# A change to a kernel

A Trainium2 kernel in raw Bass. Each change is traced through the code before it is run; then its result is given, and at the end why.

## The inputs

From the reference program:

~~~python
D_MODEL = 1024
BATCH = 1
SEQ = 256
DEPTH = 2
N_CONV_LAYERS = DEPTH // 2
N_MLA_LAYERS = DEPTH - N_CONV_LAYERS
CONV_WIDTH = 3
V_HEAD_DIM = 128
N_HEADS = D_MODEL // V_HEAD_DIM
QK_NOPE_DIM = 128
QK_ROPE_DIM = 64
KV_LORA_RANK = D_MODEL // 4
Q_LORA_RANK = 3 * D_MODEL // 8
D_FF = -(-8 * D_MODEL // (3 * 256)) * 256
ROPE_THETA = 10000.0
RMS_EPS = 1e-6
Q_BLOCK = 128
DEPTH_2 = 1
CHUNK = 64
LEFT_CHUNKS = 8
A_HEADS = 8
A_HEAD_DIM = 64
A_WIDTH = A_HEADS * A_HEAD_DIM
REL_CLIP = 128
B_HEADS = 4
B_HEAD_DIM = 128
B_WIDTH = B_HEADS * B_HEAD_DIM
CONV_K = 4
PEER_HEADS = 8
N_KEYS = 128
N_EXPERTS = N_KEYS * N_KEYS
PEER_TOPK = 16
D_KEY = 256
PEER_BLOCK = 128
EPS = 1e-6
IN_SIZES = [A_WIDTH, A_WIDTH, A_WIDTH, 2 * B_WIDTH, B_WIDTH, B_WIDTH, B_HEADS, B_HEADS, D_MODEL, D_MODEL]
IN_COLS = sum(IN_SIZES)
_drawn_inputs = setup_inputs
def setup_inputs(seed=0):
    out = dict(first_inputs(seed))
    for name, value in second_inputs(seed + 1).items():
        if name != "x":
            out[name + "_2"] = value
    return out
def setup_inputs(seed=0):
    import zlib
    import numpy as np
    out = dict(_drawn_inputs(seed))
    spreads = {}
    factors = {'conv_ffn_norm_g': 5.12,
     'kv_norm_g': 8.0,
     'kv_latent_norm_g': 8.0,
     'mla_norm_g': 8.0,
     'mla_q_norm_g': 8.0,
     'mla_ffn_norm_g': 5.635,
     'b_ada_2': 3.042,
     'norm1_g_2': 8.0,
     'conv_b_2': 200.0,
     'b_igate_2': 64.0,
     'rel_bias_2': 8.0,
     'mlstm_norm_g_2': 29.341,
     'norm2_g_2': 21.28,
     'final_g_2': 21.281}
    for name, (base, spread) in spreads.items():
        noise = np.random.default_rng([zlib.crc32(name.encode()), seed]).standard_normal(out[name].shape)
        drawn = base * np.exp(spread * noise) if base else spread * noise
        out[name] = __import__('jax').numpy.asarray(drawn.astype(out[name].dtype))
    for name, factor in factors.items():
        out[name] = (out[name] * factor).astype(out[name].dtype)
    return out
~~~

## The kernel

This version passes the check below. Parts that the changes do not touch are left out, as marked.

~~~python
from contextlib import ExitStack
import numpy as np
import concourse.bass as bass
from concourse import mybir
ALU = mybir.AluOpType
ACT = mybir.ActivationFunctionType
F32 = mybir.dt.float32
F32R = mybir.dt.float32r
U32 = mybir.dt.uint32
I32 = mybir.dt.int32
AX = mybir.AxisListType.X
P = 128
T = 256
TB = T // P
D = 1024
DC = D // P
FF = 2816
FT = FF // P
HEADS = 8
NOPE, ROPE = 128, 64
KVR, QR = 256, 384
KC, QC = KVR // P, QR // P
EPS = 1e-6
MLA_SCALE = float(NOPE + ROPE) ** -0.5
CW = 3
CK = 4
AH, AHD = 8, 64
BH, BD = 4, 128
# ... lines 29 to 37 left out
STAGES = [("conv_in", 3 * DC), ("conv_out", DC), ("ffn1", 3 * FT), ("latent", 7), ("uq", 6), ("ukv", 4),
          ("attn_out", DC), ("ffn2", 3 * FT), ("proj", 45), ("branch", DC), ("mix_out", DC),
          ("peer_q", 2 * PH), ("peer", 2 * NK)]
FIRST = {}
BLOCKS = 0
for _name, _count in STAGES:
    FIRST[_name] = BLOCKS
    BLOCKS += _count
NORMS = [("conv", DC, 1), ("ffn1", DC, 1), ("mla", DC, 2), ("qlat", QC, 1), ("kvlat", KC, 1), ("ffn2", DC, 1),
         ("final", DC, 0), ("mix", DC, 1), ("peer", DC, 1), ("final2", DC, 0)]
NORM_NO = {n: i for i, (n, _, _) in enumerate(NORMS)}
GAIN = {}
GAINS = 0
for _name, _count in [("conv", DC), ("ffn1", DC), ("kv", DC), ("mla", DC), ("kvlat", KC), ("qlat", QC), ("ffn2", DC),
# ... lines 52 to 56 left out
def block_no(const, trip=None, per_trip=1):
    return (const, trip, per_trip)
def number(block):
    const, trip, per_trip = block
    return const if trip is None else const + trip * (RING * per_trip)
def lap(block):
    const, trip, per_trip = block
    return const // RING if trip is None else const // RING + trip * per_trip
def after(block, k):
    return (block[0] + k,) + block[1:]
def wait(eng, sem, value):
    if isinstance(value, int) and value <= 0:
        return
    eng.wait_ge(sem, value)
CONST = {}
CONSTS = 0
for _name, _count in [("ident", P), ("iota", P), ("mask", 3 * P), ("ones", P), ("upto", P), ("past0", P + 1),
# ... lines 74 to 76 left out
def build(nc, stream, ada, gains, consts, positions, x_in, band_bias, gate_bias, sub_keys, out):
    with ExitStack() as ctx:
        place = [(nc.sbuf_base + 63) // 64 * 64]
        def sem(name):
            return ctx.enter_context(nc.semaphore(name))
        def sb(name, shape, dt=F32):
            t = nc.alloc_sbuf_tensor_at(name, shape, dt, offset=place[0])
            place[0] += (int(np.prod(shape[1:])) * 4 + 31) // 32 * 32
            assert place[0] <= nc.sbuf_usable_end, (name, place[0])
            return t
        h = sb("h", [P, DC, T])
        xh = sb("xh", [P, DC, T], F32R)
        xl = sb("xl", [P, DC, T], F32R)
        raw = sb("raw", [P, RING, 1024])
        wh = sb("wh", [P, RING, 1024], F32R)
        wl = sb("wl", [P, RING, 1024], F32R)
        gv = sb("gv", [P, GAINS])
        mod = sb("mod", [P, 6 * DC])
        modg = sb("modg", [P, 2, DC])
# ... lines 96 to 103 stand in the diff
        w32 = sb("w32", [P, T])
        ph = sb("ph", [P, RING, T], F32R)
        pl = sb("pl", [P, RING, T], F32R)
        arena = (place[0] + 63) // 64 * 64
# ... lines 108 to 112 left out
        yh = sb("yh", [P, DC, T], F32R)
        yl = sb("yl", [P, DC, T], F32R)
        sq = sb("sq", [P, DC, T])
# ... lines 116 to 138 left out
        qn = sb("qn", [P, HEADS, T])
        qpe = sb("qpe", [P, 2, 2, T])
        kn = sb("kn", [P, HEADS, T])
        vm = sb("vm", [P, TB, HEADS, NOPE])
# ... lines 143 to 163 left out
        bias = sb("bias", [P, AH, 3 * P])
# ... lines 165 to 181 left out
        wk = ctx.enter_context(nc.psum_tensor("wk", [P, 4, 512], F32))
        acc = ctx.enter_context(nc.psum_tensor("acc", [P, 4, 512], F32))
        def acc_tile(j):
            return acc[:, j // 2, (j % 2) * T:(j % 2 + 1) * T]
        raw_in = [sem(f"raw_in{i}") for i in range(RING)]
# ... lines 187 to 198 stand in the diff
        gate_copied = sem("gate_copied")
        gated = sem("gated")
        conved = sem("conved")
        conved_hi = sem("conved_hi")
        conved_lo = sem("conved_lo")
        res_add = sem("res_add")
# ... lines 205 to 221 left out
        mixed_lo = sem("mixed_lo")
# ... lines 223 to 253 left out
        branch_lo = sem("branch_lo")
# ... lines 255 to 273 left out
        def const(name):
            a, b = CONST[name]
            return cst[:, a:b]
        def gain(name, k=0):
            return gv[:, GAIN[name] + k:GAIN[name] + k + 1]
        def squares_before(name):
            return sum(n for _, n, _ in NORMS[:NORM_NO[name]])
        def scaled_before(name):
            return sum(n * max(k, 1) for _, n, k in NORMS[:NORM_NO[name]])
        def normed_before(name):
            return sum(n * k for _, n, k in NORMS[:NORM_NO[name]])
        added = {name: i * DC for i, name in enumerate(["conv_out", "ffn1", "attn_out", "ffn2", "mix_out", "peer"])}
# ... lines 286 to 294 stand in the diff
                for k in range(RING):
                    sp.wait_ge(lo_ready, i * RING + (k - RING + 1))
                    sp.dma_start(raw[:, k], stream[bass.ds(i * RING + k, 1)].rearrange("a p n -> (a p) n")
                                 ).then_inc(raw_in[k], 16)
            for n in range(BLOCKS // RING * RING, BLOCKS):
                sp.wait_ge(lo_ready, n - RING + 1)
                sp.dma_start(raw[:, n % RING], stream[n]).then_inc(raw_in[n % RING], 16)
            sp.wait_ge(scaled, scaled_before("final2") + DC)
            sp.dma_start(out, sq[:]).then_inc(out_sent, 16)
            sp.wait_ge(out_sent, 16)
        @block.gpsimd
        def _(pool):
            pool.wait_ge(csilu_ready, 1)
# ... lines 308 to 313 stand in the diff
                part, k = divmod(n, DC)
                pool.wait_ge(ada_in[n % 2], (n // 2 + 1) * 16)
                if k == 0:
# ... lines 317 to 330 stand in the diff
            pool.dma_start(sk[:], sub_keys).then_inc(band_in, 16)
            pool.dma_start(gbias[:], gate_bias).then_inc(band_in, 16)
        @block.tensor
        def _(pe):
            def three(out_ap, a_hi, a_lo, b_hi, b_lo, start, stop, skip=False):
                pe.matmul(out_ap, a_hi, b_hi, start=start, stop=False, skip_group_check=skip)
                pe.matmul(out_ap, a_hi, b_lo, start=False, stop=False, skip_group_check=skip)
                return pe.matmul(out_ap, a_lo, b_hi, start=False, stop=stop, skip_group_check=skip)
            def ready(blk):
                pe.wait_ge(lo_ready, number(blk) + 1)
            def piece(w, blk, lo, hi):
                return w[:, blk[0] % RING, lo:hi]
            def features(blk, bank, ah, al, first_wait=None):
                ready(blk)
                for c in range(DC):
                    if first_wait is not None:
                        pe.wait_ge(normed, first_wait + c + 1)
                    mm = three(wk[:, bank, 0:T], piece(wh, blk, c * P, c * P + P), piece(wl, blk, c * P, c * P + P),
                               ah[:, c], al[:, c], c == 0, c == DC - 1)
                mm.then_inc(block_used, 1)
            def tokens(blk, bank, ah, al, n, first_wait=None):
                ready(blk)
                if first_wait is not None:
                    pe.wait_ge(normed, first_wait + DC)
                for b in range(TB):
                    for c in range(DC):
# ... lines 357 to 369 stand in the diff
                wait(pe, gate_copied, c)
                features(blk, 0, xh, xl, normed_before("conv") if first else None)
                wait(pe, gated, c)
                features(after(blk, 1), 1, xh, xl)
                wait(pe, conved, c)
                features(after(blk, 2), 2, xh, xl)
# ... lines 376 to 389 stand in the diff
                def w2(blk, j, start, stop):
                    ready(blk)
                    pe.wait_ge(hid_lo, base + j + 1)
                    for o in range(DC):
                        mm = three(acc_tile(o), piece(wh, blk, o * P, o * P + P), piece(wl, blk, o * P, o * P + P),
# ... lines 395 to 401 stand in the diff
                    pe.wait_ge(silu_ready, base + j)
                    features(blk, b0, xh, xl)
                    pe.wait_ge(hid_ready, base + j)
                    features(after(blk, 1), (b0 + 1) % RING, xh, xl)
                    w2(after(blk, 2), j - 1, start, False)
                triple(1, block_no(first + 2), True)
                with pe.Fori(2, FT) as j:
                    triple(j, block_no(first - 1, j), False)
                w2(block_no(first + 3 * FT - 1), FT - 1, False, True)
            ffn("ffn1", "ffn1", 0)
            norm_sums("mla")
            base = normed_before("mla")
            for k in range(7):
                blk = block_no(FIRST["latent"] + k)
                wait(pe, lat_read, k - 2)
                if k == 0:
                    features(blk, blk[0] % RING, xh, xl, base)
                elif k < 4:
                    features(blk, blk[0] % RING, xh, xl)
                elif k == 4:
                    features(blk, blk[0] % RING, yh, yl, base + DC)
                else:
                    features(blk, blk[0] % RING, yh, yl)
            norm_sums("qlat")
            norm_sums("kvlat")
            pe.wait_ge(normed, normed_before("qlat") + QC)
            for k in range(6):
                blk = block_no(FIRST["uq"] + k)
                wait(pe, uq_read, k - 2)
                ready(blk)
                for t in range(2):
                    for c in range(QC):
                        at = (t * QC + c) * P
                        mm = three(wk[:, k % RING, t * T:(t + 1) * T], piece(wh, blk, at, at + P), piece(wl, blk, at, at + P),
                                   lath[:, KC + c], latl[:, KC + c], c == 0, c == QC - 1)
                mm.then_inc(block_used, 1)
            pe.wait_ge(normed, normed_before("kvlat") + KC)
            pe.wait_ge(uq_read, 6)
            for k in range(4):
                blk = block_no(FIRST["ukv"] + k)
# ... lines 442 to 444 left out
                if k < 2:
                    for t in range(4):
                        for c in range(KC):
                            at = c * 512 + t * P
                            mm = three(wk[:, b + t // 2, (t % 2) * T:(t % 2 + 1) * T], piece(wh, blk, at, at + P),
                                       piece(wl, blk, at, at + P), lath[:, c], latl[:, c], c == 0, c == KC - 1)
                else:
                    for t in range(TB):
                        for c in range(KC):
                            mm = three(wk[:, b + t], lath[:, c, t * P:(t + 1) * P], latl[:, c, t * P:(t + 1) * P],
                                       piece(wh, blk, c * 512, c * 512 + 512), piece(wl, blk, c * 512, c * 512 + 512),
                                       c == 0, c == KC - 1)
                mm.then_inc(block_used, 1)
            def attention(kind):
                h0 = attention_base(kind)
                def scores(i):
                    for b in range(TB):
# ... lines 462 to 465 left out
                        if kind == "latent":
                            r = 32 * (i % 4)
                            pe.matmul(bank, qn[:, i, b * P:(b + 1) * P], kn[:, i, 0:n], start=True, stop=False)
                            for s in range(2):
                                mm = pe.matmul(bank, qpe[r:r + 32, s, i // 4, b * P:(b + 1) * P], kpe[r:r + 32, s, 0:n],
                                               start=False, stop=s == 1, tile_position=(r, 0))
                        else:
                            r = AHD * (i % 2)
                            mm = pe.matmul(bank, qa[r:r + AHD, i // 2, b * P:(b + 1) * P], ka[r:r + AHD, i // 2, 0:n],
                                           start=True, stop=True)
                        mm.then_inc(scored, 1)
                def turn(i):
                    n = h0 + i
                    wait(pe, pt_ready, n - 1)
                    for b in range(TB):
                        pe.wait_ge(probs, TB * n + b + 1)
                        for k in range(b + 1):
                            at = (b + k) * P
                            mm = pe.transpose(acc[:, n % 2, at:at + P], pr[:, b, k * P:(k + 1) * P], const("ident"))
                    mm.then_inc(turned, 1)
                def mix(i):
                    n = h0 + i
                    pe.wait_ge(pt_ready, n + 1)
                    if kind == "latent":
                        wait(pe, mixed_lo, i - 1)
                        o = acc[:, 2 + n % 2, 0:T]
                        pe.matmul(o, vm[:, 0, i], pt[:, n % 2, 0:T], start=True, stop=False, skip_group_check=True)
                        pe.matmul(acc[:, 2 + n % 2, P:T], vm[:, 1, i], pt[:, n % 2, T:3 * P], start=False, stop=True,
                                  skip_group_check=True).then_inc(mixed, 1)
                    else:
                        r = AHD * (i % 2)
                        bank = 2 + (i // 2) % 2
                        wait(pe, mixed_lo, HEADS + i // 2 - 1 if i >= 4 else 0)
                        for t in range(TB):
                            mm = pe.matmul(acc[r:r + AHD, bank, t * P:T], va[:, t, i // 2, r:r + AHD],
                                           pt[:, n % 2, 2 * t * P:2 * t * P + T - t * P],
                                           start=t == 0, stop=t == 1, skip_group_check=True)
                        mm.then_inc(mixed, 1)
                count = HEADS if kind == "latent" else AH
                scores(0)
                for i in range(count):
                    if i + 1 < count:
                        scores(i + 1)
                    turn(i)
                    if i >= 1:
                        mix(i - 1)
                mix(count - 1)
# ... lines 513 to 519 stand in the diff
            for j in range(6 * DC):
                mm = pe.matmul(wk[:, 0, j:j + 1], ada_acc[:, j // DC, (j % DC) * P:(j % DC + 1) * P], const("ones")[:, 0:1],
                               start=True, stop=True)
            mm.then_inc(mod_summed, 1)
            norm_sums("mix")
            pe.wait_ge(mod_ready, 1)
            base = normed_before("mix")
            for k in range(45):
                blk = block_no(FIRST["proj"] + k)
# ... lines 529 to 533 left out
                if k == 0:
                    tokens(blk, bank, xh, xl, 2 * BH, base)
                elif 9 <= k < 17:
                    tokens(blk, bank, xh, xl, P)
                else:
                    features(blk, bank, xh, xl)
            pe.wait_ge(proj_act, 36)
            pe.wait_ge(silu2, 2 * BH)
            for i in range(BH):
                pe.wait_ge(decays, i + 1)
                for b in range(TB):
# ... lines 545 to 547 left out
                    if b == 0:
                        pe.matmul(wk[:, 0, 0:P + 1], const("upto"), rr[:, 0, 0:P + 1], start=True, stop=True)
                    else:
                        pe.matmul(wk[:, 0, 0:T + 1], const("upto"), rr[:, 1], start=True, stop=False, skip_group_check=True)
                        pe.matmul(wk[:, 0, 0:P + 1], const("ones"), rr[:, 0, 0:P + 1], start=False, stop=True,
                                  skip_group_check=True)
# ... lines 554 to 556 left out
                    for k in range(b + 1):
                        mm = pe.transpose(wk[:, 2, k * P:(k + 1) * P], sv[:, k * P:(k + 1) * P], const("ident"))
                    mm.then_inc(w_turned, 1)
                    pe.wait_ge(st_ready, unit + 1)
                    wait(pe, m_out, unit)
                    for k in range(b + 1):
                        mm = pe.matmul(wk[:, 3, 0:P], st[:, k * P:(k + 1) * P], vb[:, k, i], start=k == 0, stop=k == b)
                    mm.then_inc(m_mixed, 1)
            pe.wait_ge(m_normed, 1)
            for i in range(BH):
                wait(pe, m_gated, i - 1)
                for b in range(TB):
                    mm = pe.transpose(wk[:, 2 * (i % 2), b * P:(b + 1) * P], hb[:, b, i], const("ident"))
                mm.then_inc(m_turned, 1)
            pe.wait_ge(m_gated, BH)
            attention("band")
            pe.wait_ge(mixed_lo, HEADS + AH // 2)
            pe.wait_ge(m_lo, BH)
            for k in range(DC):
                blk = block_no(FIRST["branch"] + k)
                ready(blk)
                wait(pe, branch_sum, k - 1)
                for s in range(2):
                    for c in range(4):
                        at = (4 * s + c) * P
# ... lines 582 to 589 stand in the diff
                wait(pe, qp_ready, k - 2)
                features(blk, blk[0] % RING, xh, xl, base if k == 0 else None)
            pe.wait_ge(qp_ready, 2 * PH)
            pe.wait_ge(band_in, 48)
            for b in range(TB):
                for g in range(4):
                    n = 4 * b + g
                    wait(pe, key_read, n - 3)
                    for j in range(4):
                        mm = pe.matmul(wk[:, n % 4, j * P:(j + 1) * P], qp[:, 4 * g + j, b * P:(b + 1) * P], sk[:, 4 * g + j],
                                       start=True, stop=True)
                    mm.then_inc(key_scored, 1)
            for b in range(TB):
                pe.wait_ge(keys_ready, b + 1)
                for s in range(3):
                    mm = pe.transpose(acc[:, b, s * P:(s + 1) * P], key[:, s].rearrange("p h k -> p (h k)"), const("ident"))
                mm.then_inc(keys_turned, 1)
            def gate_group(g, par, first):
                pe.wait_ge(hot_ready, g + 1)
                wait(pe, gates_kept, g - 1 if not first else 0)
                for j in range(4):
                    mm = pe.matmul(wk[:, par, j * P:(j + 1) * P], hot[:, par, 1, j], hot[:, par, 0, j], start=True, stop=True)
                mm.then_inc(hot_used, 1)
# ... lines 613 to 617 left out
            p0 = FIRST["peer"]
            def experts_in(blk, bank):
                features(blk, bank, xh, xl)
            def experts_out(blk, i, k, start, stop):
                ready(blk)
                pe.wait_ge(w_lo, i + 1)
                for o in range(DC):
                    mm = three(acc_tile(o), piece(wh, blk, o * P, o * P + P), piece(wl, blk, o * P, o * P + P),
                               ph[:, k], pl[:, k], start and o % 2 == 0, stop, skip=True)
                mm.then_inc(block_used, 1)
# ... lines 628 to 638 left out
            norm_sums("final2")
        @block.scalar
        def _(sc_e):
            def hi(blk):
                n = number(blk)
                sc_e.wait_ge(raw_in[blk[0] % RING], (lap(blk) + 1) * 16)
                wait(sc_e, block_used, n - (RING - 1))
                nc.scalar.activation(wh[:, blk[0] % RING], raw[:, blk[0] % RING], ACT.Copy).then_inc(hi_ready, 1)
            def ahead(blk):
                if blk[1] is None and blk[0] + LEAD >= BLOCKS:
                    return
# ... lines 650 to 665 stand in the diff
                        sc_e.wait_ge(scaled, sc0 + s * n + c + 1)
                        if b is None:
                            ins = nc.scalar.activation(dst[:, off + c], sq[:, c], ACT.Copy)
                        else:
# ... lines 670 to 687 stand in the diff
                wait(sc_e, gated, c)
                nc.scalar.activation(gc[:], wk[:, 0, 0:T], ACT.Copy).then_inc(gate_copied, 1)
                ahead(after(blk, 1))
                ahead(after(blk, 2))
                sc_e.wait_ge(conved, c + 1)
                dst = yh[:, c] if isinstance(c, int) else yh[:, bass.ds(c, 1)].rearrange("p a t -> p (a t)")
                nc.scalar.activation(dst, cv[:, 2], ACT.Copy).then_inc(conved_hi, 1)
# ... lines 695 to 707 stand in the diff
                    nc.scalar.activation(sg[:], wk[:, b0, 0:T], ACT.Silu).then_inc(silu_ready, 1)
                def split_hid(j, used_before):
                    sc_e.wait_ge(hid_ready, base + j + 1)
                    sc_e.wait_ge(block_used, used_before)
                    nc.scalar.activation(hidh[:], hid[:], ACT.Copy).then_inc(hid_hi, 1)
                ahead(block_no(first))
                silu(block_no(first), 0)
                ahead(block_no(first + 1))
# ... lines 716 to 721 left out
                triple(1, block_no(first + 2))
                with sc_e.Fori(2, FT) as j:
                    triple(j, block_no(first - 1, j))
                last = block_no(first + 3 * FT - 1)
                split_hid(FT - 1, number(last))
                ahead(last)
            ffn("ffn1", "ffn1", 0, 0)
            norm("mla", h, res_add, DC, splits=[(xh, 0, None), (yh, 0, None)])
            for k in range(7):
                ahead(block_no(FIRST["latent"] + k))
            norm("qlat", lat[:, KC:], lat_read, 4, splits=[(lath, KC, None)])
            norm("kvlat", lat, splits=[(lath, 0, None)])
            for k in range(6):
                ahead(block_no(FIRST["uq"] + k))
            for k in range(4):
                ahead(block_no(FIRST["ukv"] + k))
            def attention(kind):
                h0 = attention_base(kind)
                for i in range(HEADS + 2):
                    if i < HEADS:
                        for b in range(TB):
# ... lines 743 to 745 left out
                            nc.scalar.activation(pr[:, b, 0:(b + 1) * P], sc[:, b, 0:(b + 1) * P], ACT.Exp,
                                                 bias=stat[:, 0, TB * i + b:TB * i + b + 1],
                                                 accum_out=stat[:, 1, TB * i + b:TB * i + b + 1]).then_inc(expd, 1)
                    if 1 <= i <= HEADS:
# ... lines 750 to 753 left out
                    if i >= 2:
                        j = i - 2
                        if kind == "latent":
                            sc_e.wait_ge(mixed, j + 1)
                            nc.scalar.activation(yh[:, j], acc[:, 2 + j % 2, 0:T], ACT.Copy).then_inc(mixed_hi, 1)
                        elif j % 2 == 1:
                            sc_e.wait_ge(mixed, h0 + j + 1)
# ... lines 761 to 768 stand in the diff
            for k in range(45):
                blk = block_no(FIRST["proj"] + k)
                ahead(blk)
# ... lines 772 to 778 left out
                src = wk[:, blk[0] % RING, 0:T]
                by_token = src.rearrange("p (b n) -> p b n", b=TB)
                if k < 13:
                    ins = nc.scalar.activation(vb[:, :, k - 9], by_token, ACT.Copy)
                elif k < 17:
                    ins = nc.scalar.activation(va[:, :, k - 13], by_token, ACT.Copy)
                elif k < 21:
                    ins = nc.scalar.activation(qa[:, k - 17], src, ACT.Copy)
                elif k < 25:
                    ins = nc.scalar.activation(ka[:, k - 21], src, ACT.Copy)
                elif k < 29:
                    ins = nc.scalar.activation(ob[:, k - 25], src, ACT.Sigmoid)
                else:
                    c = k - 29
                    ins = nc.scalar.activation((ga if c < DC else gb)[:, c % DC], src, ACT.Sigmoid)
                ins.then_inc(proj_act, 1)
            sc_e.wait_ge(gates_ready, 1)
            nc.scalar.activation(gw[:, :, 1], gw[:, :, 0], ACT.Exp, scale=-1.0).then_inc(gate_exp, 1)
            sc_e.wait_ge(gate_exp, 1)
            nc.scalar.activation(gw[:, :, 2], gw[:, :, 1], ACT.Ln, bias=cols[:, 3:4]).then_inc(gate_exp, 1)
            for i in range(BH):
                for b in range(TB):
# ... lines 801 to 803 left out
                    nc.scalar.activation(dm[:, 1:n + 1], dm[:, 1:n + 1], ACT.Exp, bias=ms[:, 0, unit:unit + 1]
# ... lines 805 to 810 left out
                    nc.scalar.activation(uc[:, 3, 0:P], hb[:, b, i], ACT.Square, accum_out=ms[:, 4, unit:unit + 1]
                                         ).then_inc(m_sq, 1)
            sc_e.wait_ge(m_sq, TB * BH)
            nc.scalar.activation(ms[:, 5], ms[:, 4], ACT.Sqrt, bias=cols[:, 0:1], scale=1.0 / BD).then_inc(m_root, 1)
            for i in range(BH):
                sc_e.wait_ge(m_gated, i + 1)
                nc.scalar.activation(yh[:, 4 + i], uc[:, i % 2], ACT.Copy).then_inc(m_hi, 1)
            attention("band")
            for k in range(DC):
# ... lines 820 to 828 stand in the diff
                used(blk)
                nc.scalar.activation(qp[:, k], wk[:, blk[0] % RING, 0:T], ACT.Copy).then_inc(qp_ready, 1)
            for b in range(TB):
                sc_e.wait_ge(best_sub, b + 1)
# ... lines 833 to 844 left out
            p0 = FIRST["peer"]
# ... lines 846 to 866 left out
            norm("final2", h, res_add, 5 * DC)
        @block.vector
        def _(dve):
            v = nc.vector
            done = [0]
            def chain(ins):
                done[0] += 1
                ins.then_inc(step, 1)
                dve.wait_ge(step, done[0])
            def lo(blk):
                s = blk[0] % RING
                dve.wait_ge(hi_ready, number(blk) + 1)
                v.tensor_tensor(wl[:, s], raw[:, s], wh[:, s].bitcast(F32), ALU.subtract).then_inc(lo_ready, 1)
            def ahead(blk):
                if blk[1] is None and blk[0] + LEAD >= BLOCKS:
                    return
                lo(after(blk, LEAD))
            def used(blk):
                dve.wait_ge(block_used, number(blk) + 1)
            def norm(name, src, splits=(), dst=None):
                n = NORMS[NORM_NO[name]][1]
                sc0, hi0 = scaled_before(name), normed_before(name)
# ... lines 889 to 897 stand in the diff
                        scale(dst[0], c, dst[1][:, c])
                    return
                for s, (g, th, tl, off, shift) in enumerate(splits):
                    def rest(c):
                        dve.wait_ge(normed_hi, hi0 + s * n + c + 1)
                        a, b = sq[:, c], th[:, off + c].bitcast(F32)
                        if shift is None:
                            ins = v.tensor_tensor(tl[:, off + c], a, b, ALU.subtract)
                        else:
                            ins = v.scalar_tensor_tensor(out=tl[:, off + c], in0=a, in1=b, op0=ALU.add, op1=ALU.subtract,
                                                         scalar=mod[:, shift * DC + c:shift * DC + c + 1])
                        ins.then_inc(normed, 1)
                    for c in range(n):
                        if s > 0:
                            dve.wait_ge(normed, hi0 + (s - 1) * n + c + 1)
                        scale(g, c, sq[:, c])
                        if c >= 1:
                            rest(c - 1)
                    rest(n - 1)
            def gain_of(name):
                return lambda c: gain(name, c)
            def columns(t, base=0):
                return lambda c: t[:, base + c:base + c + 1]
            v.memset(cols[:, 0:1], EPS).then_inc(set_up, 1)
            v.memset(cols[:, 1:2], float(np.pi / 2)).then_inc(set_up, 1)
            v.memset(cols[:, 2:3], 0.0).then_inc(set_up, 1)
            v.memset(cols[:, 3:4], 1.0).then_inc(set_up, 1)
# ... lines 925 to 930 stand in the diff
            chain(v.tensor_scalar(ang[:, 2], ang[:, 2], -ROUND, None, ALU.add))
            for k, part in enumerate(TWO_PI_PARTS):
                chain(v.scalar_tensor_tensor(out=ang[:, 1], in0=ang[:, 2], scalar=-part, in1=ang[:, 1],
                                             op0=ALU.mult, op1=ALU.add))
# ... lines 935 to 943 stand in the diff
                        t[:, c * width + k:c * width + k + 1]
                w0 = GAIN["conv_w"]
                taps = gv[:, w0:w0 + CW * DC]
                base = c * (CW + 1)
# ... lines 948 to 951 left out
                wait(dve, conved_lo, c)
# ... lines 953 to 969 left out
                v.tensor_tensor(tile(yl), cv[:, 2], tile(yh).bitcast(F32), ALU.subtract).then_inc(conved_lo, 1)
# ... lines 971 to 973 left out
            def add_out(stage, factor=None):
                for c in range(DC):
                    blk = block_no(FIRST[stage] + c)
                    ahead(blk)
                    used(blk)
                    src = wk[:, blk[0] % RING, 0:T]
                    if factor is None:
                        ins = v.tensor_tensor(h[:, c], h[:, c], src, ALU.add)
                    else:
                        ins = v.scalar_tensor_tensor(out=h[:, c], in0=src, scalar=factor(c), in1=h[:, c], op0=ALU.mult,
                                                     op1=ALU.add)
                    ins.then_inc(res_add, 1)
            add_out("conv_out")
            def ffn(stage, norm_name, turn):
                first = FIRST[stage]
                base = turn * FT
                b0 = first % RING
                norm(norm_name, h, splits=[(gain_of(norm_name), xh, xl, 0, None)])
                def product(blk, j):
                    used(blk)
                    dve.wait_ge(silu_ready, base + j + 1)
                    wait(dve, hid_lo, base + j)
                    v.tensor_tensor(hid[:], sg[:], wk[:, (b0 + 1) % RING, 0:T], ALU.mult).then_inc(hid_ready, 1)
                def rest(j):
                    dve.wait_ge(hid_hi, base + j + 1)
# ... lines 999 to 1015 left out
                for c in range(DC):
                    v.tensor_tensor(h[:, c], h[:, c], acc_tile(c), ALU.add).then_inc(res_add, 1)
# ... lines 1018 to 1041 left out
            for k in range(6):
# ... lines 1043 to 1048 left out
                elif k == 5:
# ... lines 1050 to 1052 left out
                    for s in range(2):
# ... lines 1054 to 1061 left out
                        ins = v.tensor_tensor(qpe[:, 1, s], rt[:, 1, T:2 * T], rt[:, 0, T:2 * T], ALU.add)
# ... lines 1063 to 1076 left out
            def attention(kind):
# ... lines 1078 to 1097 left out
                for i in range(HEADS + 2):
# ... lines 1099 to 1103 left out
                    if i >= 2:
                        j = i - 2
                        if kind == "latent":
                            dve.wait_ge(mixed_hi, j + 1)
                            v.tensor_tensor(yl[:, j], acc[:, 2 + j % 2, 0:T], yh[:, j].bitcast(F32), ALU.subtract
                                            ).then_inc(mixed_lo, 1)
                        elif j % 2 == 1:
                            dve.wait_ge(mixed_hi, HEADS + j // 2 + 1)
                            v.tensor_tensor(yl[:, j // 2], acc[:, 2 + (j // 2) % 2, 0:T], yh[:, j // 2].bitcast(F32),
                                            ALU.subtract).then_inc(mixed_lo, 1)
# ... lines 1114 to 1125 left out
            for k in range(45):
                blk = block_no(FIRST["proj"] + k)
                ahead(blk)
                if k == 0:
                    dve.wait_ge(band_in, 48)
                    used(blk)
                    for b in range(TB):
                        ins = v.tensor_tensor(gt[:, b], wk[:, blk[0] % RING, b * P:b * P + 2 * BH], gbias[:], ALU.add)
                        if b == 0:
                            ins.then_inc(step, 1)
                            done[0] += 1
                    ins.then_inc(proj_dve, 1)
                elif k < 9:
# ... lines 1139 to 1146 left out
                    for t in range(1, CK):
# ... lines 1148 to 1151 left out
                        else:
                            ins.then_inc(conv2, 1)
# ... lines 1154 to 1162 left out
            for i in range(BH):
                wait(dve, decay_sums, TB * i)
                for b in range(TB):
# ... lines 1166 to 1171 left out
                    else:
                        ins.then_inc(decays, 1)
# ... lines 1174 to 1198 left out
            for i in range(BH):
# ... lines 1200 to 1205 left out
                v.tensor_tensor(yl[:, 4 + i], uc[:, i % 2], yh[:, 4 + i].bitcast(F32), ALU.subtract).then_inc(m_lo, 1)
            attention("band")
            for k in range(DC):
# ... lines 1209 to 1215 left out
                wait(dve, branch_lo, k)
                v.tensor_tensor(uc[:, 2], uc[:, 0], uc[:, 1], ALU.add).then_inc(branch_sum, 1)
                dve.wait_ge(branch_hi, k + 1)
                v.tensor_tensor(xl[:, k], uc[:, 2], xh[:, k].bitcast(F32), ALU.subtract).then_inc(branch_lo, 1)
# ... lines 1220 to 1223 left out
            def top16(values, spare, out_v, out_i, last_sem=None):
# ... lines 1225 to 1230 left out
                if last_sem is None:
                    chain(ins)
                else:
                    ins.then_inc(last_sem, 1)
# ... lines 1235 to 1273 left out
            def one_hot(g, par, first):
                wait(dve, hot_used, g - 1 if not first else 0)
# ... lines 1276 to 1280 left out
                ins.then_inc(hot_ready, 1)
# ... lines 1282 to 1312 left out
            for c in range(DC):
                v.scalar_tensor_tensor(out=h[:, c], in0=acc_tile(c), scalar=mod[:, 5 * DC + c:5 * DC + c + 1], in1=h[:, c],
                                       op0=ALU.mult, op1=ALU.add).then_inc(res_add, 1)
# ... lines 1316 to 1342 left out
    half = ROPE // 2
# ... lines 1344 to 1392 left out
    x_in = f(x)[0].reshape(T, DC, P).transpose(2, 1, 0)
# ... lines 1394 to 1403 left out
~~~

## The check

Each version is built for the chip and then run in the instruction-level simulator with its race detector on. The run must end, and the outputs must be finite and agree with the reference within bounds. A version can fail by a data race, a semaphore race, a deadlock, NaN or inf, wrong values, a read of memory that it has not written, or a refusal by the build. The simulator fills memory that was never written with NaN and refuses most reads of bytes that still belong to an earlier tile.

## Change 1, to the kernel above

~~~diff
--- before.py
+++ after.py
@@ -96,8 +96,9 @@
         cst = sb("cst", [P, CONSTS])
         cols = sb("cols", [P, 4])
         csilu = sb("csilu", [P, DC])
-        sd = sb("sd", [P, T])
-        rs = sb("rs", [P, T])
+        sd = sb("sd", [P, TB])
+        rsd = sb("rsd", [P, TB])
+        diag = sb("diag", [P, TB, P])
         i_t = sb("i_t", [P, 3, T])
         peer_at = place[0]
         act = sb("act", [P, T])
@@ -187,12 +188,15 @@
         hi_ready = sem("hi_ready")
         lo_ready = sem("lo_ready")
         block_used = sem("block_used")
+        x_landed = [sem("x_landed0"), sem("x_landed1")]
         const_in = sem("const_in")
         band_in = sem("band_in")
         set_up = sem("set_up")
         squares = sem("squares")
         summed = sem("summed")
         rooted = sem("rooted")
+        diag_ready = sem("diag_ready")
+        spread_out = sem("spread_out")
         scaled = sem("scaled")
         normed_hi = sem("normed_hi")
         normed = sem("normed")
@@ -286,9 +290,11 @@
         def attention_base(kind):
             return 0 if kind == "latent" else HEADS
         block = ctx.enter_context(nc.Block())
-        CONST_LOADS = 4
+        CONST_LOADS = 3
         @block.sync
         def _(sp):
+            for half in range(2):
+                sp.dma_start(h[:, half * 4:half * 4 + 4], x_in[:, half * 4:half * 4 + 4]).then_inc(x_landed[half], 16)
             for n in range(RING):
                 sp.dma_start(raw[:, n], stream[n]).then_inc(raw_in[n], 16)
             with sp.Fori(1, BLOCKS // RING) as i:
@@ -308,6 +314,9 @@
             def load(n):
                 part, k = divmod(n, DC)
                 pool.dma_start(ada_w[:, n % 2], ada[k * P:(k + 1) * P, part * D:(part + 1) * D]).then_inc(ada_in[n % 2], 16)
+            def load_next(n):
+                if n + 2 < 6 * DC:
+                    load(n + 2)
             load(0)
             load(1)
             for n in range(6 * DC):
@@ -317,14 +326,14 @@
                     pool.tensor_scalar(ada_acc[:, part], ada_w[:, n % 2], csilu[:, k:k + 1], None, ALU.mult
                                        ).then_inc(ada_scaled, 1)
                     pool.wait_ge(ada_scaled, n + 1)
+                    load_next(n)
                 else:
                     wait(pool, ada_added, part * (DC - 1) + k - 1)
                     pool.tensor_scalar(ada_p[:], ada_w[:, n % 2], csilu[:, k:k + 1], None, ALU.mult
                                        ).then_inc(ada_scaled, 1)
                     pool.wait_ge(ada_scaled, n + 1)
+                    load_next(n)
                     pool.tensor_tensor(ada_acc[:, part], ada_acc[:, part], ada_p[:], ALU.add).then_inc(ada_added, 1)
-                if n + 2 < 6 * DC:
-                    load(n + 2)
             pool.wait_ge(ada_added, 6 * (DC - 1))
             pool.wait_ge(mod_summed, 1)
             pool.dma_start(bias[:], band_bias).then_inc(band_in, 16)
@@ -357,13 +366,23 @@
                         mm = three(wk[:, bank, b * P:b * P + n], ah[:, c, b * P:(b + 1) * P], al[:, c, b * P:(b + 1) * P],
                                    piece(wh, blk, c * P, c * P + n), piece(wl, blk, c * P, c * P + n), c == 0, c == DC - 1)
                 mm.then_inc(block_used, 1)
-            def norm_sums(name):
+            def norm_sum(name, c):
+                pe.wait_ge(squares, squares_before(name) + c + 1)
                 n = NORMS[NORM_NO[name]][1]
-                base = squares_before(name)
-                for c in range(n):
-                    pe.wait_ge(squares, base + c + 1)
-                    mm = pe.matmul(wk[:, 3, 0:T], const("ones"), sq[:, c], start=c == 0, stop=c == n - 1)
-                mm.then_inc(summed, 1)
+                for b in range(TB):
+                    mm = pe.matmul(wk[:, 3, b:b + 1], sq[:, c, b * P:(b + 1) * P], const("ones")[:, 0:1],
+                                   start=c == 0 and b == 0, stop=c == n - 1, skip_group_check=True)
+                if c == n - 1:
+                    mm.then_inc(summed, 1)
+            def norm_spread(name):
+                pe.wait_ge(diag_ready, NORM_NO[name] + 1)
+                for b in range(TB):
+                    mm = pe.matmul(wk[:, 3, T + b * P:T + (b + 1) * P], const("ones"), diag[:, b], start=True, stop=True)
+                mm.then_inc(spread_out, 1)
+            def norm_sums(name, first=0):
+                for c in range(first, NORMS[NORM_NO[name]][1]):
+                    norm_sum(name, c)
+                norm_spread(name)
             pe.wait_ge(const_in, 16 * CONST_LOADS)
             norm_sums("conv")
             def conv_tile(c, blk, first):
@@ -376,14 +395,17 @@
             conv_tile(0, block_no(0), True)
             with pe.Fori(1, DC) as c:
                 conv_tile(c, block_no(0, c), False)
-            def add_out(stage, ah, al, done, count):
+            def add_out(stage, ah, al, done, count, norm):
                 for c in range(DC):
                     blk = block_no(FIRST[stage] + c)
                     if c == 0:
                         pe.wait_ge(done, count)
                     wait(pe, res_add, added[stage] + c - 2 if c >= RING else 0)
                     features(blk, blk[0] % RING, ah, al)
-            add_out("conv_out", yh, yl, conved_lo, DC)
+                    if c >= 2:
+                        norm_sum(norm, c - 2)
+                norm_sums(norm, DC - 2)
+            add_out("conv_out", yh, yl, conved_lo, DC, "ffn1")
             def ffn(stage, norm, turn):
                 first = FIRST[stage]
                 base = turn * FT
@@ -395,7 +417,6 @@
                                    hidh[:], hidl[:], start and o % 2 == 0, stop, skip=True)
                     mm.then_inc(block_used, 1)
                 b0 = first % RING
-                norm_sums(norm)
                 features(block_no(first), b0, xh, xl, normed_before(norm))
                 features(block_no(first + 1), (b0 + 1) % RING, xh, xl)
                 def triple(j, blk, start):
@@ -513,7 +534,7 @@
             pe.wait_ge(ukv_read, 4)
             pe.wait_ge(trig, 3)
             attention("latent")
-            add_out("attn_out", yh, yl, mixed_lo, HEADS)
+            add_out("attn_out", yh, yl, mixed_lo, HEADS, "ffn2")
             ffn("ffn2", "ffn2", 1)
             norm_sums("final")
             pe.wait_ge(ada_added, 6 * (DC - 1))
@@ -582,8 +603,7 @@
                         mm = three(wk[:, 2 * (k % 2) + s, 0:T], piece(wh, blk, at, at + P), piece(wl, blk, at, at + P),
                                    yh[:, 4 * s + c], yl[:, 4 * s + c], c == 0, c == 3)
                 mm.then_inc(block_used, 1)
-            add_out("mix_out", xh, xl, branch_lo, DC)
-            norm_sums("peer")
+            add_out("mix_out", xh, xl, branch_lo, DC, "peer")
             base = normed_before("peer")
             for k in range(2 * PH):
                 blk = block_no(FIRST["peer_q"] + k)
@@ -650,16 +670,20 @@
                 hi(after(blk, LEAD))
             def used(blk):
                 sc_e.wait_ge(block_used, number(blk) + 1)
-            def norm(name, src, src_sem=None, src_base=0, splits=(), sources=None):
+            def square(name, c, src, src_sem=None, src_base=0):
+                if c == 0:
+                    wait(sc_e, normed, normed_before(name))
+                if src_sem is not None:
+                    sc_e.wait_ge(src_sem, src_base + c + 1)
+                nc.scalar.activation(sq[:, c], src[:, c], ACT.Square).then_inc(squares, 1)
+            def norm(name, src, src_sem=None, src_base=0, splits=(), first=0):
                 n = NORMS[NORM_NO[name]][1]
                 sc0 = scaled_before(name)
-                wait(sc_e, normed, normed_before(name))
-                for c in range(n):
-                    if src_sem is not None:
-                        sc_e.wait_ge(src_sem, src_base + c + 1)
-                    nc.scalar.activation(sq[:, c], src[:, c], ACT.Square).then_inc(squares, 1)
+                nc.scalar.preload_act_table(ACT.Sqrt)
+                for c in range(first, n):
+                    square(name, c, src, src_sem, src_base)
                 sc_e.wait_ge(summed, NORM_NO[name] + 1)
-                nc.scalar.activation(sd[:], wk[:, 3, 0:T], ACT.Sqrt, bias=cols[:, 0:1], scale=1.0 / (n * P)
+                nc.scalar.activation(sd[:], wk[:, 3, 0:TB], ACT.Sqrt, bias=cols[:, 0:1], scale=1.0 / (n * P)
                                      ).then_inc(rooted, 1)
                 for s, (dst, off, b) in enumerate(splits):
                     for c in range(n):
@@ -670,18 +694,21 @@
                             ins = nc.scalar.activation(dst[:, off + c], sq[:, c], ACT.Identity,
                                                        bias=mod[:, b * DC + c:b * DC + c + 1])
                         ins.then_inc(normed_hi, 1)
-            sc_e.dma_start(h[:], x_in).then_inc(const_in, 16)
             sc_e.dma_start(gv[:], gains).then_inc(const_in, 16)
             sc_e.dma_start(cst[:], consts).then_inc(const_in, 16)
             sc_e.dma_start(pos_i[:], positions.partition_broadcast(P)).then_inc(const_in, 16)
             sc_e.wait_ge(const_in, 16 * CONST_LOADS)
+            hi(block_no(0))
+            sc_e.wait_ge(set_up, 5)
+            for c in range(DC):
+                sc_e.wait_ge(x_landed[c // 4], 16)
+                square("conv", c, h)
+            hi(block_no(1))
+            norm("conv", h, splits=[(xh, 0, None)], first=DC)
             nc.scalar.activation(csilu[:], gv[:, GAIN["c"]:GAIN["c"] + DC], ACT.Silu).then_inc(csilu_ready, 1)
             sc_e.wait_ge(angles, 1)
             nc.scalar.activation(ang[:, 7], ang[:, 3], ACT.Sin).then_inc(trig, 1)
             nc.scalar.activation(ang[:, 6], ang[:, 4], ACT.Sin, bias=cols[:, 1:2], scale=-1.0).then_inc(trig, 1)
-            hi(block_no(0))
-            hi(block_no(1))
-            norm("conv", h, splits=[(xh, 0, None)])
             def conv_tile(c, blk):
                 ahead(blk)
                 used(blk)
@@ -695,13 +722,17 @@
             conv_tile(0, block_no(0))
             with sc_e.Fori(1, DC) as c:
                 conv_tile(c, block_no(0, c))
-            for c in range(DC):
-                ahead(block_no(FIRST["conv_out"] + c))
+            def add_out(stage, norm_name):
+                for c in range(DC):
+                    ahead(block_no(FIRST[stage] + c))
+                    if c >= 1:
+                        square(norm_name, c - 1, h, res_add, added[stage])
+            add_out("conv_out", "ffn1")
             def ffn(stage, norm_name, turn, res):
                 first = FIRST[stage]
                 base = turn * FT
                 b0 = first % RING
-                norm(norm_name, h, res_add, res, splits=[(xh, 0, None)])
+                norm(norm_name, h, res_add, res, splits=[(xh, 0, None)], first=DC - 1)
                 def silu(blk, j):
                     used(blk)
                     wait(sc_e, hid_ready, base + j)
@@ -761,8 +792,7 @@
                             nc.scalar.activation(yh[:, j // 2], acc[:, 2 + (j // 2) % 2, 0:T], ACT.Copy
                                                  ).then_inc(mixed_hi, 1)
             attention("latent")
-            for c in range(DC):
-                ahead(block_no(FIRST["attn_out"] + c))
+            add_out("attn_out", "ffn2")
             ffn("ffn2", "ffn2", 1, 2 * DC)
             norm("final", h, res_add, 3 * DC)
             norm("mix", h, scaled, scaled_before("final"), splits=[(xh, 0, 0)])
@@ -820,9 +850,8 @@
                 ahead(block_no(FIRST["branch"] + k))
                 sc_e.wait_ge(branch_sum, k + 1)
                 nc.scalar.activation(xh[:, k], uc[:, 2], ACT.Copy).then_inc(branch_hi, 1)
-            for c in range(DC):
-                ahead(block_no(FIRST["mix_out"] + c))
-            norm("peer", h, res_add, 4 * DC, splits=[(xh, 0, 3)])
+            add_out("mix_out", "peer")
+            norm("peer", h, res_add, 4 * DC, splits=[(xh, 0, 3)], first=DC - 1)
             for k in range(2 * PH):
                 blk = block_no(FIRST["peer_q"] + k)
                 ahead(blk)
@@ -889,9 +918,14 @@
                 dve.wait_ge(rooted, NORM_NO[name] + 1)
                 wait(dve, scaled, sc0)
                 wait(dve, normed, hi0)
-                chain(v.reciprocal(rs[:], sd[:]))
+                chain(v.reciprocal(rsd[:], sd[:]))
+                for b in range(TB):
+                    ins = v.tensor_scalar(diag[:, b], const("ident"), rsd[:, b:b + 1], None, ALU.mult)
+                ins.then_inc(diag_ready, 1)
+                dve.wait_ge(spread_out, NORM_NO[name] + 1)
+                rs = wk[:, 3, T:2 * T]
                 def scale(g, c, to):
-                    v.scalar_tensor_tensor(out=to, in0=src[:, c], scalar=g(c), in1=rs[:], op0=ALU.mult,
+                    v.scalar_tensor_tensor(out=to, in0=src[:, c], scalar=g(c), in1=rs, op0=ALU.mult,
                                            op1=ALU.mult).then_inc(scaled, 1)
                 if dst is not None:
                     for c in range(n):
@@ -925,6 +959,9 @@
             v.memset(z[:, 0:CW - 1], 0.0).then_inc(set_up, 1)
             dve.wait_ge(set_up, 5)
             dve.wait_ge(const_in, 16 * CONST_LOADS)
+            lo(block_no(0))
+            lo(block_no(1))
+            norm("conv", h, splits=[(gain_of("conv"), xh, xl, 0, None)])
             chain(v.tensor_copy(ang[:, 0], pos_i[:]))
             chain(v.tensor_scalar(ang[:, 1], ang[:, 0], gain("inv_freq"), None, ALU.mult))
             chain(v.tensor_scalar(ang[:, 2], ang[:, 1], float(1 / (2 * np.pi)), ROUND, ALU.mult, ALU.add))
@@ -935,9 +972,6 @@
             chain(v.tensor_scalar(ang[:, 3], ang[:, 1], PI_BELOW, -PI_BELOW, ALU.min, ALU.max))
             v.scalar_tensor_tensor(out=ang[:, 4], in0=ang[:, 3], scalar=-1.0, in1=ang[:, 3], op0=ALU.mult, op1=ALU.max
                                    ).then_inc(angles, 1)
-            lo(block_no(0))
-            lo(block_no(1))
-            norm("conv", h, splits=[(gain_of("conv"), xh, xl, 0, None)])
             def conv_tile(c, blk):
                 def at(t, k=0, width=1):
                     return t[:, bass.ds(c * width + k, 1)] if not isinstance(c, int) else \
~~~

### Trace

1. The hunks in order.
 - `sd` shrinks to [P,TB]. `rs` in SBUF goes, and `rsd` and `diag` come.
 - New semaphores `x_landed` (two), `diag_ready` and `spread_out`.
 - `CONST_LOADS` goes from 4 to 3, and x is loaded by SP in two halves.
 - GpSimd refills `ada_w` earlier through `load_next`.
 - PE: `norm_sum` writes columns 0:2 of `wk` bank 3, `norm_spread` writes columns 256:512 of bank 3, and `add_out` interleaves the sums of the next norm. `ffn` and "peer" lose their own sums.
 - ACT: `square`, a Sqrt table preload, a narrow Sqrt, a reordered start, and squares inside `add_out`.
 - DVE: reciprocal, two diagonals, and `rs = wk[:, 3, T:2 * T]` read from PSUM by every `scale`. The angles move after the conv norm.

2. Arithmetic of the norm. With `sq[:, c, b*P:(b+1)*P]` stationary and one ones column moving, out[token,0] is the sum over features, in column b. The start flag is set only at c=0, b=0. It clears the bits of the bank, so b=1 finds a clear bit and overwrites, and later c values add. `diag[:, b]` holds rsd[q] at (q,q), so ones.T @ diag gives rsd[q] on every partition. Each spread matmul is a group of its own; its bit clear leaves data alone. Values and shapes agree.

3. Operand rules. `scale` has in0 in SBUF and in1 in PSUM, one PSUM tensor input, which the Trainium skill's PSUM page allows. PE reads `diag` from SBUF. `rsd` is read after a `chain` wait. The second diagonal's increment covers the first because VectorE is strict FIFO. Rewriting `diag` comes after an earlier `spread_out` wait. The Trainium skill does not say anything about the builder call `preload_act_table`; nothing rests on it here.

4. Start. Is `h` landed before its readers? ACT waits `x_landed[c // 4]` at 16 for each c; DVE reads `h` only after `rooted`, which follows all eight squares. Three loads remain on `const_in`, so 48 is the full count. ACT's `set_up` wait of 5 covers the EPS column and has five memsets behind it. ACT queues csilu and Sin after the norm, and DVE queues the angles after its norm, so no cycle arises.

5. GpSimd. `load(n+2)` overwrites `ada_w[:, n % 2]` after `ada_scaled >= n+1`, when its only reader is finished. At n=46 and 47 nothing is loaded.

6. `add_out`. The conv banks 0, 1, 2 and `c-2 if c >= RING` give RING=3; two blocks split ahead give LEAD=2. At c=2 PE runs features(2), then wants square 0. ACT makes it in its trip 1, after hi(c+2)=hi(3), which needs one used block, and after the first `res_add`. DVE adds tile 0 once block 0 is used. At c=7 PE wants square 5, and then `norm_sums(norm, 6)` wants 6 and 7. ACT's loop makes 6, and `norm(..., first=DC-1)` makes 7, waiting for `res+8`. All counts are reached; no circle appears. Features stay in banks 0 to 2.

7. Could early squares hit `sq` or bank 3 while in use? For "ffn1" the c=0 square waits for the conv `normed` total, hence for the last DVE reader. For "peer", PE starts mix_out after `branch_lo` 8, which follows the branch reads in bank 3. For "ffn2", `mixed_lo` 8 precedes the first matmul. These close.

8. `rs` now lives in bank 3 until the last `scale`. Who writes bank 3 next, and what orders it? For conv, ffn1, mla, qlat, kvlat and ffn2, a later norm's first square waits `normed_before(...)`, which counts DVE's tail instructions after every scale. ukv waits for kvlat's `normed`, and the first proj block for mix's. Peer's key matmuls wait for `qp_ready`, behind features that needed all of `normed`.

9. "final" is `("final", DC, 0)`: it adds nothing to `normed`, so `normed_before("mix") == normed_before("final")`. ACT runs `norm("mix", h, scaled, scaled_before("final"), ...)`, so square 0 of mix waits only for the first `scaled` of final. PE, after `norm_spread("final")`, runs 48 matmuls into bank 0 and then `norm_sum("mix", 0)`, which needs one mix square. It writes `wk[:, 3, 0:1]`, all four quadrants.

10. Meanwhile DVE has final scales 1 to 7 to issue, each reading `wk[:, 3, T:2*T]`. Does PE wait for them? Its waits are `ada_added`, `squares` +1, and later `mod_ready` after the sums. `squares` +1 carries only scaled +1. Mix sum c is ordered after scale c, never after scale c+1. So the PE write of sum 0 and DVE's reads 1 to 7 in the same bank and quadrants are unordered. The bytes differ (columns 0 and 1 against 256 to 511), but the Trainium skill's PSUM page makes the hazard one of bank × quadrant, even at disjoint columns. The 48 matmuls may take longer than seven scales, yet that is duration, not order.

11. Does the old code share this? It read bank 3 only in ACT's Sqrt, and `rs` was in SBUF, so the weak `scaled` chain was enough.

12. The DVE lines around final and the mod computation are left out. If DVE waited for `mod_summed` before final, the new `diag_ready` wait would hang, but no printed line shows that order.

13. Weighing: the sums, counts and startup look sound. The one fault that the printed lines establish is the unordered PE write against DVE reads in bank 3 between final and mix. The doubt is whether the detector judges by bank and by order, rather than by byte or by time. The forecast is a data race through a PSUM bank conflict.

Verdict before the run: it fails with a data race (chance of passing: 35 in 100).

### Result

The version failed with a data race.

~~~text
PsumBankConflict: PSUM bank conflict (core 0): PE WRITE(wk) and the earlier DVE READ(wk) both use PSUM bank 3, partitions 0-31, and nothing orders them: the earlier instruction is DVE instruction #597 and engine PE is only synchronized with DVE instructions through #590.
Prior Instruction I-7321 : DVE TensorScalarPtr out=[dt.float32@h_49_set+1792:[[2048, 128], [1, 256]]] in=[dt.float32@h_49_set+1792:[[2048, 128], [1, 256]], dt.float32@gv_55_set+52:[[202, 128], [1, 1]], dt.float32@wk_set+1792:[[2048, 128], [1, 256]]] op0=AluOpType.mult reverse0=False op1=AluOpType.mult reverse1=False apply_transpose=False is_tensor_scalar_addr=False is_scalar_tensor_tensor=True is_tensor_tensor_scan=False negate_second_output=False  update:S[scaled]++1
Current Instruction I-2302 :  PE Matmult wait:S[squares]>=46 out=[dt.float32@wk_set+1536:[[2048, 128], [1, 1]]] in=[dt.float32@cst_58_set+640:[[1282, 128], [1, 1]], dt.float32@sq_73_set:[[2048, 128], [1, 128]]] start_tensor_calc=True stop_tensor_calc=False tile_size=(128, 128) tile_position=(0, 0) 
~~~

## Trying a fix

Step 10 found it. The Matmult waiting `squares` >= 46 (45 before mix, plus one) is mix sum 0. DVE #597 writes `h` chunk 7 in final, and PE is synchronized only through #590. PE needs all eight final increments of `scaled` before writing bank 3.

~~~diff
--- before.py
+++ after.py
@@ -543,4 +543,5 @@
                                start=True, stop=True)
             mm.then_inc(mod_summed, 1)
+            pe.wait_ge(scaled, scaled_before("mix"))
             norm_sums("mix")
             pe.wait_ge(mod_ready, 1)
~~~

`scaled_before("mix")` counts final's eight scales, so every final read of bank 3 precedes mix sum 0. Those scales need only final's `spread_out`, already issued, and mix's scales come after the wait, so no cycle and no uncounted increment arises. The other printed norms are guarded by `normed`. The remaining risk is a later fault in the left-out branch or peer lines, which the first failure hid. Chance of passing: 85 in 100.

The patched version passed the check.

The run confirms that the wait orders mix sum 0 after all eight final scales, and that no later fault stops the check; the patched version was not run on a chip. It cures the fault and adds no order beyond what a shared bank needs. It gives up the overlap of PE's first mix sums with final scales 1 to 7; mix squares can still start early. The printed lines show no second place to mend. One norm is an exception to the try's sentence about `normed`: `final2` adds nothing to it either, but needs no such wait, since PE's stream ends with its sums and spread. The DVE call of final stands in left-out lines, so the run, not the printed code, settles that the new wait closes no cycle.

## Why change 1 failed

The deciding rule is the Trainium skill's PSUM page's, and the checker applies it: two engines that access one bank in one 32-partition quadrant must be ordered, even at different columns.

Before the change the sums also wrote bank 3, but `rs` lay in SBUF, so no scale read that bank.

On a chip the page gives `PSUM_COLLISION` with wrong read data when the accesses overlap. The 48 one-column matmuls only delay PE.

The trace in hindsight. The forecast was right, and steps 9 and 10 decided it. Step 11 is too wide: "It read bank 3 only in ACT's Sqrt" holds only for the norms: the branch, key and `m_mixed` matmuls also put results in bank 3. The result settles step 13's doubt: the detector judges by bank and by order. Step 12's hang is ruled out by the patched version, which ran to its end. The definitions of RING and LEAD are left out; step 6 inferred RING=3 and LEAD=2 from printed uses.

To carry over. When an operand moves from SBUF into a PSUM bank, find what orders each of its accesses against every access by another engine, reads included, to that bank in the same 32-partition quadrants. Check especially a norm that adds nothing to the semaphore guarding the others.
